# A change to a kernel

A Trainium2 kernel in raw Bass. Each change is traced through the code before it is run; then its result is given, and at the end why.

## The inputs

From the reference program:

~~~python
D_MODEL = 1024
BATCH = 1
SEQ = 256
DEPTH = 2
MIX_WIDTH = D_MODEL
M_HEADS = 4
M_HEAD_DIM = (MIX_WIDTH // 2) // M_HEADS
M_WIDTH = M_HEADS * M_HEAD_DIM
A_HEADS = 8
A_HEAD_DIM = (MIX_WIDTH - M_WIDTH) // A_HEADS
A_WIDTH = A_HEADS * A_HEAD_DIM
D_FF = 4 * D_MODEL
CONV_WIDTH = 5
M_CHUNK = 64
DILATED_PATTERNS = ((128, 1), (512, 4), (2048, 16))
BAND_BLOCK = 64
ROPE_THETA = 10000.0
NORM_EPS = 1e-6
NEG_INF = -1e30
IN_SPLITS = (M_WIDTH, M_WIDTH, M_WIDTH, M_WIDTH, 2 * M_HEADS, 2 * M_HEADS, A_WIDTH, A_WIDTH, A_WIDTH)
IN_WIDTH = 4 * M_WIDTH + 4 * M_HEADS + 3 * A_WIDTH
N_MIXERS = 2
POOL_WINDOWS = (2, 4, 8, 16)
POOL_GROUPS = len(POOL_WINDOWS)
POOL_GROUP_DIM = D_MODEL // POOL_GROUPS
N_HEADS = 16
N_KV_GROUPS = 4
HEADS_PER_GROUP = N_HEADS // N_KV_GROUPS
HEAD_DIM = D_MODEL // N_HEADS
Q_DIM = N_HEADS * HEAD_DIM
KV_DIM = N_KV_GROUPS * HEAD_DIM
N_BRANCHES = 3
IN_PROJ_DIM = Q_DIM + 2 * N_BRANCHES * KV_DIM + N_BRANCHES * N_HEADS
CMP_STRIDE = 16
def setup_inputs(seed=0):
    out = dict(first_inputs(seed))
    for name, value in second_inputs(seed + 1).items():
        if name != "x":
            out[name + "_2"] = value
    return out
def setup_inputs(seed=0):
    import zlib
    import numpy as np
    out = dict(_drawn_inputs(seed))
    spreads = {}
    factors = {'gate_i_b': 8.0,
     'head_norm_g': 3.848,
     'nsa_pe_k_2': 8.0,
     'nsa_w1_k_2': 3.085,
     'nsa_w2_k_2': 3.171,
     'nsa_pe_v_2': 3.909}
    for name, (base, spread) in spreads.items():
        noise = np.random.default_rng([zlib.crc32(name.encode()), seed]).standard_normal(out[name].shape)
        drawn = base * np.exp(spread * noise) if base else spread * noise
        out[name] = __import__('jax').numpy.asarray(drawn.astype(out[name].dtype))
    for name, factor in factors.items():
        out[name] = (out[name] * factor).astype(out[name].dtype)
    return out
~~~

## The kernel

This version passes the check below. Parts that the changes do not touch are left out, as marked.

~~~python
import contextlib
import math
from contextlib import ExitStack
from dataclasses import dataclass
import numpy as np
import concourse.bass as bass
from concourse import mybir
F32 = mybir.dt.float32
F32R = mybir.dt.float32r
I32 = mybir.dt.int32
ALU = mybir.AluOpType
ACT = mybir.ActivationFunctionType
AX = mybir.AxisListType
P = 128
S = 256
D = 1024
KB = D // P
# ... lines 18 to 76 left out
        self.last = (None, 0)
class Signal:
    def __init__(self, sem, order=None):
        self.sem, self.order = sem, order
        self.n, self.count, self.at, self.more, self.key = 0, 0, {}, {}, None
        self.told = {}
        self.begun = self.ended = None
    def up(self, *key, by=1):
        self.count += 1
        key = key or (f"event {self.count}",)
        by += self.more.get(key, 0)
        self.n += by
        self.at[key] = self.n
        self.key = key
        if self.order is not None:
            self.order.last = (self.sem, self.n)
        return self.sem, by
    def of(self, *key):
        if key in self.told:
            other, event = self.told[key]
            return other.sem, other.at.get(event, 0)
        return self.sem, self.at.get(key, 0)
    def tell(self, key, other, *event):
        self.told[key] = other, event
    def mark(self, *key):
        self.at[key] = self.n
# ... lines 103 to 107 left out
        self.begun, self.key = self.n, None
    def second_side(self):
        self.ended, self.n, self.key = (self.n, self.key), self.begun, None
    def join(self):
        n, key = self.ended
# ... lines 113 to 118 left out
    def then_inc(self, sem, by):
        return self
class Counting:
    def one(self, *a, **k):
        return Blank()
    wait_ge = dma_start = matmul = transpose = activation = tensor_tensor = one
# ... lines 125 to 138 left out
    def wait_ge(self, sem, value):
        if value > self.seen.get(sem, 0):
            self.e.wait_ge(sem, value)
            self.seen[sem] = value
# ... lines 143 to 150 left out
        last = [s.order.last if s.order is not None else None for s in self.signals]
# ... lines 152 to 200 left out
class Banks:
    def __init__(self, psum, emptied):
        self.psum, self.emptied = psum, emptied
        self.of = {}
        self.restart()
    def restart(self):
        self.n, self.use = 0, {}
    def hold(self, e, b, *use):
        before = self.use.get(b)
# ... lines 210 to 212 left out
        self.use[b] = use
        self.of[use] = b
        return self.psum[:, b, :]
    def note(self, b, *use):
        self.use[b] = use
    def settle(self, *use):
        self.n, self.use = 0, {b: use for b in range(8)}
    def take(self, e, *use):
        b = self.n % 4
        self.n += 1
        return self.hold(e, b, *use)
    def next(self, e, *use):
        return self.hold(e, self.n % 4, *use)
    def get(self, *use):
        return self.psum[:, self.of[use], :]
# ... lines 228 to 233 left out
    def cols(key, a):
        n = a.shape[1]
        kk = 4 if n > 256 else 8
        for k0 in range(0, KB, kk):
            add((*key, k0 // kk), a[k0 * P:(k0 + kk) * P], kk, n)
# ... lines 239 to 267 left out
    for kind in ("k", "v"):
# ... lines 269 to 281 left out
def build(nc, d, out, tables):
    at, cons_cols, units, place = tables
    dense = len(units) - N_EXP * d["experts"].shape[1]
    with ExitStack() as ctx:
        def sem(name):
            return ctx.enter_context(nc.semaphore(name))
        def sb(name, cols, dt=F32, rows=P):
            return ctx.enter_context(nc.sbuf_tensor(name, [rows, cols], dt))
        psum = ctx.enter_context(nc.psum_tensor("psum", [P, 8, 512], F32))
# ... lines 291 to 298 left out
        HTH = sb("HTH", 8 * S, F32R)[:].rearrange("p (b j s) -> p b j s", b=2, j=4)
        HTL = sb("HTL", 8 * S, F32R)[:].rearrange("p (b j s) -> p b j s", b=2, j=4)
        XA = XT[:].rearrange("p (h k s) -> p h k s", h=2, k=KB)
        XTH, XTL = XA[:, 0], XA[:, 1]
        XP = XT[:].rearrange("p (k s) -> p k s", k=KB)
        XM = XT[:].rearrange("p (k s h) -> p h k s", k=KB, h=2)
# ... lines 305 to 316 left out
        filled, used = Signal(sem("s_filled")), Signal(sem("s_used"))
        a_order, v_order = Order(), Order()
        a_bank, a_done = Signal(sem("s_a_bank"), a_order), Signal(sem("s_a_done"), a_order)
        v_bank, v_done = Signal(sem("s_v_bank"), v_order), Signal(sem("s_v_done"), v_order)
        high, low = Signal(sem("s_high")), Signal(sem("s_low"))
        p_done = Signal(sem("s_p_done"))
        banks = Banks(psum, (a_bank, v_bank))
# ... lines 324 to 329 left out
        ident = C("ident")
# ... lines 331 to 351 left out
        def A(a, n):
            return AR[:, a:a + n]
        def two(r):
            return r.rearrange("p (t n) -> p t n", t=2)
        def tile(t):
            return slice(t * P, t * P + P)
# ... lines 358 to 372 left out
        def hi_lo(u):
            k, n = units[u]
            h = (u % NHL) * UNIT
            return [t[:, h:h + k * n].rearrange("p (k n) -> p k n", k=k) for t in (HI, LO)]
        def split_hi(e, n=1):
            for u in range(e.u, min(e.u + n, len(units))):
                m = units[u][0] * units[u][1]
                h = (u % NHL) * UNIT
                e.wait_ge(*landed(u))
                e.wait_ge(*used.of(u - NHL))
                e.activation(HI[:, h:h + m], slot(u), ACT.Copy).then_inc(*high.up(u))
            e.u += n
        def split_lo(e, n=1):
            for u in range(e.u, min(e.u + n, len(units))):
                m = units[u][0] * units[u][1]
                h = (u % NHL) * UNIT
                e.wait_ge(*high.of(u))
                e.tensor_tensor(LO[:, h:h + m], slot(u), HI[:, h:h + m].bitcast(F32),
                                ALU.subtract).then_inc(*low.up(u))
            e.u += n
        def products(e, out_ap, pairs, start, stop):
            for n, (a, b) in enumerate(pairs):
                ins = e.matmul(out_ap, lhsT=a, rhs=b, start=start and n == 0,
                               stop=stop and n == len(pairs) - 1)
            return ins
        def next_units(e, key, n):
            assert place[key] == e.u, (key, e.u)
            e.u += n
            return range(e.u - n, e.u)
        def col_part(e, use, t, u, i, last, kinds, a, x_ready):
            hv, lv = hi_lo(u)
# ... lines 404 to 407 left out
            if kinds[t] == P:
                xh, xl = [z[:, i * kk:i * kk + kk, a:a + P] for z in
                          ((XTH, XTL) if u < dense else (XM[:, 0], XM[:, 1]))]
                first = [(z[:, k], hv[:, k, :]) for k in range(kk) for z in (xh, xl)]
            else:
                xh = XP[:, i * kk:i * kk + kk, 2 * a:2 * a + P]
                first = [(xh[:, k], hv[:, k, :]) for k in range(kk)]
            e.wait_ge(*high.of(u))
            products(e, bank[:, 0:n], first, i == 0, False)
            e.wait_ge(*low.of(u))
            ins = products(e, bank[:, 0:n], [(xh[:, k], lv[:, k, :]) for k in range(kk)], False, last)
            if t == len(kinds) - 1:
                ins.then_inc(*used.up(u))
# ... lines 421 to 424 left out
        def cols(e, use, key, kinds, x_ready, swap=0, at=None, mid=None):
            nt = len(kinds)
            kk = units[place[(*key, 0)]][0]
            n = KB // kk
            for t in range(nt):
                banks.hold(e, at[t], *use, t) if at else banks.take(e, *use, t)
            for i in range(n):
                u, = next_units(e, (*key, i), 1)
                for t in range(nt):
                    col_part(e, use, t, u, i, i == n - 1, kinds, (t ^ swap) * P, x_ready)
                if mid and i in mid:
                    mid[i]()
        def cols_by_tile(e, use, key, kinds, x_ready, swap=0, at=None, between=None):
            nt = len(kinds)
            n = KB // units[place[(*key, 0)]][0]
            for t in range(nt):
                banks.hold(e, at[t], *use, t) if at else banks.take(e, *use, t)
            us = next_units(e, (*key, 0), n)
            for t in range(nt):
                for i, u in enumerate(us):
# ... lines 445 to 450 stand in the diff
                e.wait_ge(*w)
            e.wait_ge(*high.of(u))
            for nh in range(2):
                products(e, banks.get(*use, t, nh), [
                    (z[:, hb, 2 * i + k, tile(t)], hv[:, k, half(nh)]) for k in range(2)
                    for z in ((HTH, HTL) if kinds[t] == P else (HTH,))], first and i == 0, False)
            e.wait_ge(*low.of(u))
            for nh in range(2):
# ... lines 459 to 461 left out
                if (t, nh) == (len(kinds) - 1, 1):
                    ins.then_inc(*used.up(u))
# ... lines 464 to 467 left out
        def rows(e, use, key, hb, acc, first, stop, kinds, h_ready):
# ... lines 469 to 476 left out
            us = next_units(e, (*key, 0), n)
# ... lines 478 to 485 left out
        def x_ready(name):
            return lambda t, k: [v_bank.of(name, "cols", t, k // 4 * 4)]
        def few(e, use, key, x_ready):
# ... lines 489 to 491 left out
            hv, lv = hi_lo(u)
# ... lines 493 to 495 left out
            e.wait_ge(*high.of(u))
            products(e, bank[0:n, 0:S], [(hv[:, i, :], z[:, i, :]) for i in range(KB)
                                         for z in (XTH, XTL)], True, False)
            e.wait_ge(*low.of(u))
            ins = products(e, bank[0:n, 0:S], [(lv[:, i, :], XTH[:, i, :]) for i in range(KB)],
                           False, True)
            ins.then_inc(*used.up(u))
            filled.tell(use, used, u)
        def few_evict(e, use, key):
# ... lines 505 to 507 left out
            e.activation(TG[0:n, :], banks.get(*use)[0:n, 0:S], ACT.Copy).then_inc(*a_bank.up(*use))
# ... lines 509 to 526 left out
        def turn_rows(e, name, t, src, ready, wait=0, rest=1, b=None):
# ... lines 528 to 537 left out
        def cols_hi(e, name, t):
            for k0 in range(0, KB, 4):
                e.wait_ge(*filled.of(name, "cols", t, k0))
                e.wait_ge(*a_order.last)
                e.activation(XTH[:, k0:k0 + 4, tile(t)],
                             banks.get(name, "cols", t, k0).rearrange("p (k s) -> p k s", k=4),
                             ACT.Copy).then_inc(*a_done.up(name, "cols", t, k0))
        def cols_lo(e, name, t):
            for k0 in range(0, KB, 4):
                e.wait_ge(*a_done.of(name, "cols", t, k0))
                e.wait_ge(*v_order.last)
                e.tensor_tensor(XTL[:, k0:k0 + 4, tile(t)],
                                banks.get(name, "cols", t, k0).rearrange("p (k s) -> p k s", k=4),
                                XTH[:, k0:k0 + 4, tile(t)].bitcast(F32),
                                ALU.subtract).then_inc(*v_bank.up(name, "cols", t, k0))
# ... lines 553 to 695 left out
        def att_turned(e, a, n):
# ... lines 697 to 701 left out
            e.activation(a.PT2[:, n % 2, 0:m], banks.get(a.name, "t", n)[:, 0:m],
                         ACT.Copy).then_inc(*a_bank.up(a.name, "t", n))
# ... lines 704 to 745 left out
        def rope(e, src, dst, nh, cos, sin, tmp, src_at, *use):
# ... lines 747 to 759 left out
            e.tensor_tensor(o1, o1, t[:, :, 32:64], ALU.subtract).then_inc(*v_done.up())
            e.wait_ge(*v_order.last)
            e.tensor_tensor(o2, o2, t[:, :, 0:32], ALU.add).then_inc(*v_done.up("rope", *use))
        def project_out_tensor(e, use, key, y_ready, tile1):
            for nh in range(2):
                cols_by_tile(e, (use, nh), (key, nh), BOTH, y_ready, at=[BA[nh], BA[2 + nh]],
                             between=tile1 if nh == 0 else None)
# ... lines 767 to 779 left out
                *v_bank.up(use, "down", t, nh))
        BOTH = P, P
        GS = A(4096, 2048).rearrange("p (b t n) -> p b t n", b=2, t=2)
        GG, HS = two(A(10752, 1024)), two(A(2048, 512))
# ... lines 784 to 790 stand in the diff
                cols(e, (use, "up", c), (key, "up", c), kinds, ready, swap)
            if gated:
                cols(e, (use, "gate", c), (key, "gate", c), kinds, ready, swap)
        def net_up_scalar(e, use, c, n, kinds, gated):
            hb = c % 2
            for t, kind in enumerate(kinds):
# ... lines 797 to 803 stand in the diff
        def net_gate_scalar(e, use, c, kinds):
            if PACK in kinds:
                t = len(kinds) - 1
                e.wait_ge(*filled.of(use, "gate", c, t))
                e.wait_ge(*a_order.last)
                e.activation(GG[:, c % 2, :], banks.get(use, "gate", c, t),
                             ACT.Copy).then_inc(*a_bank.up(use, "gate", c, t))
        def net_up_vector(e, use, c, n, kinds, gated):
            hb = c % 2
            for t, kind in enumerate(kinds):
# ... lines 814 to 818 left out
                if gated:
                    e.wait_ge(*filled.of(use, "gate", c, t))
                    e.tensor_tensor(g, g, banks.get(use, "gate", c, t)[:, 0:n],
                                    ALU.mult).then_inc(*v_bank.up(use, "gate", c, t))
                else:
# ... lines 824 to 829 stand in the diff
                    e.wait_ge(*a_bank.of(use, "up", c, t))
                    e.wait_ge(*a_bank.of(use, "gate", c, t))
                    for g, src in enumerate((GS[:, hb, t, :], GG[:, hb, :])):
                        for j in range(4):
                            o = (g * 4 + j) * PACK
                            ins = e.matmul(bank[:, o:o + PACK], lhsT=src[:, tile(j)], rhs=C("pairs"),
                                           start=True, stop=True)
                else:
                    e.wait_ge(*(v_bank if gated else v_done).of(use, "gate", c, t))
# ... lines 839 to 846 stand in the diff
                if kind == PACK:
                    e.wait_ge(*a_order.last)
                    e.activation(HS[:, hb, :], bank[:, 0:256], ACT.Silu).then_inc(
                        *a_done.up(use, "silu", c, t))
                else:
                    if c >= 2:
                        e.wait_ge(*filled.of(use, "downed", c - 2))
                    e.wait_ge(*a_order.last)
                    e.activation(HTH[:, hb, 0:nb, tile(t)],
                                 bank[:, 0:n].rearrange("p (j s) -> p j s", j=nb),
                                 ACT.Copy).then_inc(*a_done.up(use, "turn", c, t))
            between()
            if PACK in kinds:
                t = len(kinds) - 1
                e.wait_ge(*v_bank.of(use, "turn", c, t))
                if c >= 2:
                    e.wait_ge(*filled.of(use, "downed", c - 2))
# ... lines 864 to 871 stand in the diff
                    e.wait_ge(*a_done.of(use, "silu", c, t))
                    e.wait_ge(*v_order.last)
                    e.tensor_tensor(HS[:, hb, :], HS[:, hb, :], bank[:, 256:512],
                                    ALU.mult).then_inc(*v_bank.up(use, "turn", c, t))
                else:
                    xh = HTH[:, hb, 0:nb, tile(t)]
                    e.wait_ge(*a_done.of(use, "turn", c, t))
                    e.wait_ge(*v_order.last)
                    e.tensor_tensor(HTL[:, hb, 0:nb, tile(t)],
                                    bank[:, 0:n].rearrange("p (j s) -> p j s", j=nb),
                                    xh.bitcast(F32), ALU.subtract).then_inc(
                        *v_bank.up(use, "turn", c, t))
            between()
            if PACK in kinds:
                t = len(kinds) - 1
                hi, lo = packed_cols(hb, t)
                e.wait_ge(*a_done.of(use, "turn", c, t))
# ... lines 889 to 897 stand in the diff
            rows(e, (use, "down"), (key, "down", c), c % 2, acc, c == 0, c == last, kinds, ready)
            filled.tell((use, "downed", c), used, place[(key, "down", c, 0)] + n - 1)
        def net_tensor(e, use, key, chunks, kinds, gated, acc, ready, swap=0, tile1=None, mid=None):
            n = len(chunks)
            for c in range(n):
                net_up_tensor(e, use, key, c, kinds, gated, ready, swap, tile1)
                if mid and c in mid:
                    mid[c]()
# ... lines 906 to 915 stand in the diff
                n += 1
            return n
        def net_scalar(e, use, key, chunks, kinds, gated, tile1=None, mid=None):
            n, nt = len(chunks), len(kinds)
            if kinds == (PACK,):
                return few_scalar(e, use, key, chunks, mid)
            for c in range(n):
# ... lines 923 to 929 left out
                else:
                    split_hi(e, k)
                    net_up_scalar(e, use, c, chunks[c][1], kinds, gated)
                if gated:
                    split_hi(e, parts_of((key, "gate", c)))
                if mid and c in mid:
                    mid[c]()
                if gated:
                    net_gate_scalar(e, use, c, kinds)
                d = parts_of((key, "down", c - 2)) if c >= 2 else 0
# ... lines 940 to 949 stand in the diff
            n, kinds, early = len(chunks), (PACK,), 0
            for c in range(n):
                split_hi(e, parts_of((key, "up", c)) - early)
                net_up_scalar(e, use, c, chunks[c][1], kinds, True)
                split_hi(e, parts_of((key, "gate", c)))
# ... lines 955 to 969 left out
        def net_vector(e, use, key, chunks, kinds, gated, tile1=None, mid=None):
# ... lines 971 to 973 left out
            for c in range(n):
# ... lines 975 to 981 left out
                if gated:
                    split_lo(e, parts_of((key, "gate", c)))
                net_up_vector(e, use, c, chunks[c][1], kinds, gated)
                if nt == 2 and c == 0 and not gated:
                    split_lo(e, k - 1)
                if mid and c in mid:
                    mid[c]()
                d = parts_of((key, "down", c - 2)) if c >= 2 else 0
# ... lines 990 to 999 stand in the diff
            n, kinds, early = len(chunks), (PACK,), 0
            for c in range(n):
                split_lo(e, parts_of((key, "up", c)) - early)
                split_lo(e, parts_of((key, "gate", c)))
# ... lines 1004 to 1017 left out
        PADW = S + 4
        pad = A(0, 8 * PADW).rearrange("p (b s) -> p b s", b=8)
        kz = A(2080, 2048).rearrange("p (b h s) -> p b h s", b=4, h=2)
        qk = A(2080, 2048).rearrange("p (b s) -> p b s", b=8)
        mv, mo = two(A(4128, 1024)), two(A(5152, 1024))
        aq, ak = two(A(6176, 1024)), two(A(7200, 1024))
        qks = two(A(0, 2048))
        av = two(A(8224, 1024))
        qT = A(9248, 1024).rearrange("p (b s) -> p b s", b=4)
        Y = two(A(10272, 2048))
        W2 = two(A(12320, 2048))
        W4 = A(12320, 2048).rearrange("p (t n) -> p t n", t=4)
        PT2 = two(A(14368, 1024))
# ... lines 1031 to 1049 stand in the diff
            e.wait_ge(s_cons, 16)
            e.wait_ge(*v_done.of("forget", l))
            up, lo, on = C("upper"), C("lower"), C("ones")
            for t, dr, pairs in ((0, 0, [(up, 0)]), (1, 0, [(on, 0), (up, 1)]),
                                 (1, 1, [(lo, 1)]), (0, 1, [(lo, 0), (on, 1)])):
                for n, (m, s) in enumerate(pairs):
# ... lines 1056 to 1130 left out
        def hybrid_tensor(e, l, x_at):
            n1, n2, yn = f"n1.{l}", f"n2.{l}", f"y.{l}"
            xr = x_ready(n1)
            if l == 0:
                idle_first(e, 3)
            turn_rows(e, n1, 0, lambda k: ROWS[:, 0, tile(k)], rows_of(n1, 0), rest=l)
            def second_rows():
                turn_rows(e, n1, 1, lambda k: ROWS[:, 1, tile(k)], rows_of(n1, 1), wait=l, rest=l, b=BA[0])
            if l == 0:
# ... lines 1140 to 1151 stand in the diff
            idle(e, 1)
            scores_tensor(e, l)
            cols(e, ("ak", l), ("ak", l), BOTH, xr, mid={0: lambda: ml_turn_tensor(e, l, 0),
                                                      1: lambda: ml_gather_tensor(e, l, 0)})
            spread_sums_tensor(e, l, 1)
            idle(e, 1)
            cols(e, ("av", l), ("av", l), BOTH, xr, mid={0: lambda: ml_turn_tensor(e, l, 1),
# ... lines 1159 to 1169 left out
            def y_tile(t):
                ready = v_done.of("scaled", l), v_bank.of(("att", l), "y", 0, t, 0)
                turn_rows(e, yn, t, lambda k: Y[:, t, tile(k)], lambda nh: [ready[nh]], rest=1)
            y_tile(0)
            project_out_tensor(e, ("po", l), f"out{l}", x_ready(yn), lambda: y_tile(1))
            turn_rows(e, n2, 0, lambda k: ROWS[:, 0, tile(k)], rows_of(n2, 0))
            net_tensor(e, f"ff{l}", f"ff{l}", UP_CHUNKS, BOTH, False, BA, x_ready(n2),
                       tile1=lambda: turn_rows(e, n2, 1, lambda k: ROWS[:, 1, tile(k)],
                                               rows_of(n2, 1), wait=1, b=BA[0]))
        def evict(e, use, t, dst, n=512, f=ACT.Copy):
# ... lines 1180 to 1193 stand in the diff
            e.wait_ge(*a_order.last)
            e.activation(q4, q4, ACT.Silu).then_inc(*a_done.up("silu", l, part))
        def forget_scalar(e, l):
            ab, ex, ln = (two(sm(16, "forget", i)) for i in range(3))
# ... lines 1198 to 1223 left out
        def ml_turned(e, l, n):
            k0, k1 = ML_KEYS[n]
            m = 2 * (k1 - k0)
            for hp in range(2):
# ... lines 1228 to 1231 left out
                e.activation(PT2[:, hp, 0:m], banks.get("mt", l, n, hp)[:, 0:m],
                             ACT.Copy).then_inc(*a_bank.up("mt", l, n, hp))
        def hybrid_scalar(e, l, x_at):
# ... lines 1235 to 1243 left out
                rms_squares(e, n1, 1, x_at)
            rms_root(e, n1, 1)
            if l == 0:
                split_hi(e, AHEAD)
# ... lines 1248 to 1266 stand in the diff
            for t in range(2):
                evict(e, ("mo", l), t, mo[:, t, :], f=ACT.Sigmoid)
            split_hi(e, 2)
            silu_scalar(e, l, 1)
# ... lines 1271 to 1282 left out
            for t in range(2):
                e.wait_ge(*filled.of("qT", l, t))
                e.wait_ge(*a_order.last)
                e.activation(qT[:, :, tile(t)],
                             banks.get("qT", l, t).rearrange("p (k s) -> p k s", k=4),
                             ACT.Copy).then_inc(*a_bank.up("qT", l, t))
            ml_turned(e, l, 2)
            for t in range(2):
# ... lines 1291 to 1293 left out
                e.activation(kz[0:64, :, 0, tile(t)],
                             banks.get("kz", l, t).rearrange("p (k s) -> p k s", k=4)[0:64],
                             ACT.Copy).then_inc(*a_bank.up("kz", l, t))
# ... lines 1297 to 1313 left out
        def conv_vector(e, l, part, hf):
            for j in range(part * 4 + hf * 2, part * 4 + hf * 2 + 2):
                e.wait_ge(*a_bank.of("pad", l, part, 1))
# ... lines 1317 to 1320 left out
                for k in range(1, 5):
                    e.wait_ge(*v_order.last)
                    e.scalar_tensor_tensor(
                        qk[:, j, :], pad[:, j, k:k + S], cw[:, l, j, k:k + 1], qk[:, j, :], ALU.mult,
                        ALU.add).then_inc(*v_done.up("conv", l, part, hf, j, k))
            v_done.mark("conv", l, part, hf)
        def gates_vector(e, l):
# ... lines 1328 to 1347 left out
            e.scalar_tensor_tensor(LF, f, 0.0, ln, ALU.min,
                                   ALU.subtract).then_inc(*v_done.up("forget", l))
        def sums_vector(e, l):
# ... lines 1351 to 1355 left out
            e.tensor_tensor(CC, G[:, :, 0:8], BB, ALU.subtract).then_inc(*v_done.up("cc", l))
# ... lines 1357 to 1360 left out
        def ml_weigh(e, l, n):
# ... lines 1362 to 1379 left out
            e.tensor_tensor(en, nm, BB[:, qt, dr * 4:dr * 4 + 4],
                            ALU.subtract).then_inc(*v_done.up("ml_en", l, n))
# ... lines 1382 to 1455 left out
        def hybrid_vector(e, l, source):
# ... lines 1457 to 1475 left out
            e.memset(pad[:, :, 0:2], 0.0).then_inc(*v_done.up())
            e.wait_ge(*v_order.last)
            e.memset(pad[:, :, PADW - 2:PADW], 0.0).then_inc(*v_done.up("padded", l))
# ... lines 1479 to 1574 left out
        def pool_scalar(e):
# ... lines 1576 to 1579 left out
            for kp in range(2):
                e.wait_ge(*filled.of("px", 1, kp))
                e.wait_ge(*a_order.last)
                e.activation(PX[:, kp * 4:kp * 4 + 4, tile(1)],
                             banks.get("px", 1, kp).rearrange("p (k s) -> p k s", k=4),
                             ACT.Copy).then_inc(*a_bank.up("px", 1, kp))
# ... lines 1586 to 1635 left out
        HID = A(15360, 128)
# ... lines 1637 to 1668 left out
        def compress_tensor(e, kind, hf):
# ... lines 1670 to 1677 left out
            e.wait_ge(*low.of(u))
# ... lines 1679 to 1682 left out
            if hf:
                ins.then_inc(*used.up(u))
                filled.tell(("hid", kind), used, u)
        def compress2_tensor(e, kind):
# ... lines 1687 to 1690 left out
            e.wait_ge(*low.of(u))
            for n in range(2):
                ins = e.matmul(bank[:, 0:64], lhsT=HID, rhs=w2[n], start=n == 0, stop=n == 1)
            ins.then_inc(*used.up(u))
# ... lines 1695 to 1724 left out
        def sparse_tensor(e):
            xr = x_ready("l1")
# ... lines 1727 to 1762 left out
        def blocks_scalar(e, kind):
# ... lines 1764 to 1767 left out
            e.activation(CBH[:, kind, :, 60:62], pe3, ACT.Copy).then_inc(*a_done.up("pe", kind))
            for gp in range(2):
                for hv, _, src in block_views(kind, gp):
                    e.wait_ge(*filled.of("blocks", kind, gp))
                    e.wait_ge(*a_order.last)
                    e.activation(hv, src, ACT.Copy).then_inc(*a_done.up("blocks", kind, gp))
        def block_views(kind, gp):
            pv = banks.get("blocks", kind, gp).rearrange("p (g n r c) -> p g n r c", g=2, n=16, r=8)
            out = []
            for c in range(2):
                ps = slice(64 * c, 64 * c + 64)
                for a in range(2):
                    hv, lv = [z[ps, kind, 8 * a:8 * a + 8, gp * 30:gp * 30 + 30].rearrange(
# ... lines 1781 to 1783 left out
        def sparse_scalar(e):
# ... lines 1785 to 1790 left out
            for t in range(2):
                for kind in range(2):
                    for h in range(2):
                        e.wait_ge(*filled.of("kvc", 2, t))
                        e.wait_ge(*a_order.last)
                        e.activation(
# ... lines 1797 to 1799 left out
                            ACT.Copy).then_inc(*(a_bank.up("kvc", 2, t) if (kind, h) == (1, 1)
                                                 else a_done.up()))
                a_done.tell(("kcd", t), a_bank, "kvc", 2, t)
            for t in range(2):
                for k0 in (0, 4):
                    e.wait_ge(*filled.of("nqT", t, k0))
                    e.wait_ge(*a_order.last)
                    e.activation(NqT[:, k0:k0 + 4, tile(t)],
                                 banks.get("nqT", t, k0).rearrange("p (k s) -> p k s", k=4),
                                 ACT.Copy).then_inc(*a_bank.up("nqT", t, k0))
# ... lines 1810 to 1813 left out
            for kind in range(2):
                for t in range(2):
# ... lines 1816 to 1818 left out
                    e.activation(KZ[kind][0:64, :, 0, tile(t)],
                                 banks.get("KZ", kind, t).rearrange("p (k s) -> p k s", k=4)[0:64],
                                 ACT.Copy).then_inc(*a_bank.up("KZ", kind, t))
# ... lines 1822 to 1827 left out
            def hidden(kind):
                hv = HID.rearrange("p (g n) -> p g n", g=4)[:, :, 0:15]
# ... lines 1830 to 1838 left out
            def turn_c(qt):
                e.wait_ge(*filled.of("tc", qt))
                e.wait_ge(*a_order.last)
                e.activation(PTC[:, qt, 0:512], banks.get("tc", qt), ACT.Copy).then_inc(
# ... lines 1843 to 1852 left out
        def blocks_vector(e, kind):
# ... lines 1854 to 1856 left out
            e.tensor_tensor(CBL[:, kind, :, 60:62], pe3, CBH[:, kind, :, 60:62].bitcast(F32),
                            ALU.subtract).then_inc(*v_done.up())
            for gp in range(2):
                for i, (hv, lv, src) in enumerate(block_views(kind, gp)):
                    e.wait_ge(*a_done.of("blocks", kind, gp))
                    e.wait_ge(*v_order.last)
                    e.tensor_tensor(lv, src, hv.bitcast(F32), ALU.subtract).then_inc(
                        *(v_bank.up("blocks", kind, gp) if i == 3 else v_done.up()))
        def hidden_vector(e, kind):
            pc = sm(1, "pc")
            bank = banks.get("hid", kind)
            hv = HID.rearrange("p (g n) -> p g n", g=4)[:, :, 0:15]
# ... lines 1869 to 1881 left out
        def hidden_silu(e, kind):
            hv = HID.rearrange("p (g n) -> p g n", g=4)[:, :, 0:15]
# ... lines 1884 to 1909 left out
        def weigh_c_vector(e, qt):
# ... lines 1911 to 1921 left out
            e.tensor_tensor(w3, w3, bc3(mx, 32), ALU.subtract).then_inc(*v_done.up("wc", qt))
# ... lines 1923 to 1956 left out
        def sparse_heads(e, kind, qt):
# ... lines 1958 to 1964 left out
            for hb in range(2):
                y = NTM[:, 0:512] if kind else NY[:, qt, half(hb)]
                e.wait_ge(*v_order.last)
                e.tensor_tensor(
                    y.rearrange("p (h c) -> p h c", h=8),
                    banks.get("nsa", "y", kind, qt, hb).rearrange("p (h c) -> p h c", h=8),
                    bc3(L[:, hb * 8:hb * 8 + 8], 64), ALU.mult).then_inc(
                    *v_bank.up("nsa", "y", kind, qt, hb))
                if kind:
                    e.wait_ge(*v_order.last)
                    e.tensor_tensor(NY[:, qt, half(hb)], NY[:, qt, half(hb)], y,
                                    ALU.add).then_inc(*v_done.up("ny", qt, hb))
# ... lines 1977 to 2109 left out
        def fetched_hi(e, name, t, w):
            for k0 in range(0, KB, 4):
# ... lines 2112 to 2114 left out
                e.activation(XM[:, 0, k0:k0 + 4, t * P:t * P + w], bank[:, :, 0:w],
                             ACT.Copy).then_inc(*a_done.up(name, "cols", t, k0))
        def fetched_lo(e, name, t, w):
            for k0 in range(0, KB, 4):
                bank = banks.get(name, "cols", t, k0).rearrange("p (k s) -> p k s", k=4)
                xh, xl = (XM[:, i, k0:k0 + 4, t * P:t * P + w] for i in range(2))
                e.wait_ge(*a_done.of(name, "cols", t, k0))
                e.wait_ge(*v_order.last)
                e.tensor_tensor(xl, bank[:, :, 0:w], xh.bitcast(F32),
                                ALU.subtract).then_inc(*v_bank.up(name, "cols", t, k0))
# ... lines 2125 to 2172 left out
        def turn_lists_scalar(e, x, side):
# ... lines 2174 to 2176 left out
            e.activation(PB[:, x % 2, 0:nt, :],
                         banks.get("lists", x, side)[:, 0:nt * S].rearrange("p (t n) -> p t n", t=nt),
                         ACT.Copy).then_inc(*a_bank.up("lists", x, side))
        def scatter_scalar(e, x, st, acc, side):
            for nh in range(2):
                e.wait_ge(*expert_done(x))
                e.wait_ge(*a_order.last)
                e.activation(YE[:, st, half(nh)], psum[:, acc[nh], :],
                             ACT.Copy).then_inc(*a_bank.up("ye", x, st, side, nh))
# ... lines 2186 to 2229 left out
        def route_vector(e):
# ... lines 2231 to 2241 left out
            e.tensor_copy(LG, two(banks.get(*turned)[:, 0:16])).then_inc(*v_bank.up(*turned))
# ... lines 2243 to 2258 left out
            e.tensor_tensor(CMB, LG, bc3(mx, 8), ALU.subtract).then_inc(*v_done.up("shifted"))
# ... lines 2260 to 2262 left out
            e.scalar_tensor_tensor(KEY, bank[:, 16:24], 8.0, idx, ALU.mult,
                                   ALU.subtract).then_inc(*v_done.up())
# ... lines 2265 to 2303 left out
        def slots_vector(e, x, side):
            w = WIDTH[0 if side == "first" else side][x]
            for t in range(2):
                e.wait_ge(*v_order.last)
                e.tensor_scalar(PL[:, x % 2, t, 0:w], C("iota")[:, 0:w], AT[:, t, x:x + 1], -1.0,
                                ALU.subtract, ALU.is_equal).then_inc(
# ... lines 2310 to 2508 left out
~~~

## The check

Each version is built for the chip and then run in the instruction-level simulator with its race detector on. The run must end, and the outputs must be finite and agree with the reference within bounds. A version can fail by a data race, a semaphore race, a deadlock, NaN or inf, wrong values, a read of memory that it has not written, or a refusal by the build. The simulator fills memory that was never written with NaN and refuses most reads of bytes that still belong to an earlier tile. The race detector takes semaphore waits and drains, with what follows from them, as order. Queue order serves between TensorE's matmuls and transposes, except in the row-tile case below; on another engine it does not order a compute instruction's write after an earlier compute instruction's read, whatever the distance. It also counts as data races, when nothing orders them, two engines on one PSUM bank and 32-partition quadrant, reads included; two matmuls from different row tiles of one tiling mode into one bank and quadrant; and two Pool instructions in which different Q7 cores both read or both write the same 16 partitions, the cores being counted from each operand's start partition. A wait on an engine's compute instruction covers its earlier compute instructions. Most reads of SBUF or PSUM bytes last written under another tensor's name are refused, padding included.

## Change 1, to the kernel above

~~~diff
--- before.py
+++ after.py
@@ -445,6 +445,35 @@
                     col_part(e, use, t, u, i, i == n - 1, kinds, (t ^ swap) * P, x_ready)
                 if t == 0 and between:
                     between()
+        def across(e, use, key, x_ready):
+            for b in range(2):
+                banks.take(e, *use, b)
+            n = units[place[(*key, 0)]][0]
+            us = next_units(e, (*key, 0), KB // n)
+            for i, u in enumerate(us):
+                hv, lv = hi_lo(u)
+                last = i == len(us) - 1
+                for t in range(2):
+                    for w in x_ready(t, n * (i + 1) - 1):
+                        e.wait_ge(*w)
+                e.wait_ge(*high.of(u))
+                for b in range(2):
+                    for j in range(2):
+                        products(e, banks.get(*use, b)[:, j * S:j * S + S],
+                                 [(hv[:, k, tile(b * 2 + j)], z[:, i * n + k, :]) for k in range(n)
+                                  for z in (XTH, XTL)], i == 0 and j == 0, False)
+                e.wait_ge(*low.of(u))
+                for b in range(2):
+                    for j in range(2):
+                        ins = products(e, banks.get(*use, b)[:, j * S:j * S + S],
+                                       [(lv[:, k, tile(b * 2 + j)], XTH[:, i * n + k, :])
+                                        for k in range(n)], False, last and j == 1)
+                    if b:
+                        ins.then_inc(*used.up(u))
+                        if last:
+                            filled.tell((*use, b), used, u)
+                    elif last:
+                        ins.then_inc(*filled.up(*use, b))
         def row_part(e, use, t, u, i, kb, hb, first, stop, kinds, h_ready):
             hv, lv = hi_lo(u)
             for w in h_ready:
@@ -784,7 +813,11 @@
         def packed_cols(hb, t):
             a = t * P
             return HTH[:, hb, 0:4, a:a + PACK], HTH[:, hb, 0:4, a + PACK:a + P]
+        def still(c, gated):
+            return c >= 1 and not gated
         def net_up_tensor(e, use, key, c, kinds, gated, ready, swap, tile1=None):
+            if still(c, gated):
+                return across(e, (use, "up", c), (key, "up", c), ready)
             if len(kinds) == 2 and c == 0:
                 cols_by_tile(e, (use, "up", c), (key, "up", c), kinds, ready, swap, between=tile1)
             else:
@@ -797,7 +830,10 @@
                 f = ACT.Copy if kind == PACK else ACT.Silu if gated else ACT.Relu
                 e.wait_ge(*filled.of(use, "up", c, t))
                 if c >= 2:
-                    e.wait_ge(*filled.of(use, "turn", c - 2, len(kinds) - 1))
+                    if still(c - 2, gated):
+                        e.wait_ge(*v_done.of(use, "turn", c - 2, t))
+                    else:
+                        e.wait_ge(*filled.of(use, "turn", c - 2, len(kinds) - 1))
                 e.wait_ge(*a_order.last)
                 e.activation(GS[:, hb, t, 0:n], banks.get(use, "up", c, t)[:, 0:n],
                              f).then_inc(*a_bank.up(use, "up", c, t))
@@ -824,6 +860,8 @@
                     e.tensor_tensor(g, g, g, ALU.mult).then_inc(*v_done.up(use, "gate", c, t))
         def net_turn_tensor(e, use, c, n, kinds, gated):
             hb = c % 2
+            if still(c, gated):
+                return
             for t, kind in enumerate(kinds):
                 bank = banks.take(e, use, "turn", c, t)
                 if kind == PACK:
@@ -839,8 +877,18 @@
                     for j in range(n // P):
                         ins = e.transpose(bank[:, tile(j)], GS[:, hb, t, tile(j)], ident)
                 ins.then_inc(*filled.up(use, "turn", c, t))
-        def net_turn_scalar(e, use, c, n, kinds, between):
+        def net_turn_scalar(e, use, c, n, kinds, between, gated=True):
             hb, nb = c % 2, n // P
+            if still(c, gated):
+                for b in range(2):
+                    e.wait_ge(*v_done.of(use, "gate", c, b))
+                    if c >= 2:
+                        e.wait_ge(*filled.of(use, "downed", c - 2))
+                    e.wait_ge(*a_order.last)
+                    e.activation(HTH[:, hb, 2 * b:2 * b + 2, :],
+                                 GS[:, hb, b, :].rearrange("p (j s) -> p j s", j=2),
+                                 ACT.Copy).then_inc(*a_done.up(use, "turn", c, b))
+                return between()
             for t, kind in enumerate(kinds):
                 bank = banks.get(use, "turn", c, t)
                 e.wait_ge(*filled.of(use, "turn", c, t))
@@ -864,8 +912,18 @@
                 e.wait_ge(*a_order.last)
                 e.activation(packed_cols(hb, t)[0], HS[:, hb, :].rearrange("p (j s) -> p j s", j=4),
                              ACT.Copy).then_inc(*a_done.up(use, "turn", c, t))
-        def net_turn_vector(e, use, c, n, kinds, between):
+        def net_turn_vector(e, use, c, n, kinds, between, gated=True):
             hb, nb = c % 2, n // P
+            if still(c, gated):
+                for b in range(2):
+                    xh = HTH[:, hb, 2 * b:2 * b + 2, :]
+                    e.wait_ge(*a_done.of(use, "turn", c, b))
+                    e.wait_ge(*v_order.last)
+                    e.tensor_tensor(HTL[:, hb, 2 * b:2 * b + 2, :],
+                                    GS[:, hb, b, :].rearrange("p (j s) -> p j s", j=2),
+                                    xh.bitcast(F32), ALU.subtract).then_inc(
+                        *v_done.up(use, "turn", c, b))
+                return between()
             for t, kind in enumerate(kinds):
                 bank = banks.get(use, "turn", c, t)
                 if kind == PACK:
@@ -889,9 +947,9 @@
                 e.wait_ge(*v_order.last)
                 e.tensor_tensor(lo, HS[:, hb, :].rearrange("p (j s) -> p j s", j=4), hi.bitcast(F32),
                                 ALU.subtract).then_inc(*v_done.up(use, "low", c, t))
-        def net_down_tensor(e, use, key, c, last, acc, kinds):
-            ready = [(v_bank if kind == P else v_done).of(use, "turn" if kind == P else "low", c, t)
-                     for t, kind in enumerate(kinds)]
+        def net_down_tensor(e, use, key, c, last, acc, kinds, gated):
+            ready = [(v_done if still(c, gated) or kind != P else v_bank).of(
+                use, "turn" if kind == P else "low", c, t) for t, kind in enumerate(kinds)]
             n = 0
             while (key, "down", c, n) in place:
                 n += 1
@@ -906,10 +964,10 @@
                 if c >= 1:
                     net_turn_tensor(e, use, c - 1, chunks[c - 1][1], kinds, gated)
                 if c >= 2:
-                    net_down_tensor(e, use, key, c - 2, n - 1, acc, kinds)
+                    net_down_tensor(e, use, key, c - 2, n - 1, acc, kinds, gated)
             net_turn_tensor(e, use, n - 1, chunks[n - 1][1], kinds, gated)
-            net_down_tensor(e, use, key, n - 2, n - 1, acc, kinds)
-            net_down_tensor(e, use, key, n - 1, n - 1, acc, kinds)
+            net_down_tensor(e, use, key, n - 2, n - 1, acc, kinds, gated)
+            net_down_tensor(e, use, key, n - 1, n - 1, acc, kinds, gated)
         def parts_of(key):
             n = 0
             while (*key, n) in place:
@@ -940,10 +998,11 @@
                 one = min(d, 1) if PACK in kinds else 0
                 if c >= 1:
                     net_turn_scalar(e, use, c - 1, chunks[c - 1][1], kinds,
-                                    lambda: split_hi(e, one))
+                                    lambda: split_hi(e, one), gated)
                 split_hi(e, d - one)
             one = 1 if PACK in kinds else 0
-            net_turn_scalar(e, use, n - 1, chunks[n - 1][1], kinds, lambda: split_hi(e, one))
+            net_turn_scalar(e, use, n - 1, chunks[n - 1][1], kinds, lambda: split_hi(e, one),
+                            gated)
             split_hi(e, parts_of((key, "down", n - 2)) - one)
             split_hi(e, parts_of((key, "down", n - 1)) - (1 if nt == 2 else 0))
         def few_scalar(e, use, key, chunks, mid):
@@ -990,10 +1049,11 @@
                 one = min(d, 1) if PACK in kinds else 0
                 if c >= 1:
                     net_turn_vector(e, use, c - 1, chunks[c - 1][1], kinds,
-                                    lambda: split_lo(e, one))
+                                    lambda: split_lo(e, one), gated)
                 split_lo(e, d - one)
             one = 1 if PACK in kinds else 0
-            net_turn_vector(e, use, n - 1, chunks[n - 1][1], kinds, lambda: split_lo(e, one))
+            net_turn_vector(e, use, n - 1, chunks[n - 1][1], kinds, lambda: split_lo(e, one),
+                            gated)
             split_lo(e, parts_of((key, "down", n - 2)) - one)
             split_lo(e, parts_of((key, "down", n - 1)) - (1 if nt == 2 else 0))
         def few_vector(e, use, key, chunks, mid):
@@ -1031,19 +1091,19 @@
         HM = Y[:, :, 0:512]
         TM = A(15392, 768)
         CT = TM[0:8, 512:768]
-        raw = [two(A(12320, 1024)), two(A(13344, 1024))]
+        raw = two(A(12320, 1024))
         cw = PR("cw").rearrange("p (l b k) -> p l b k", l=2, b=8)
         G, LF, CC, BB = (two(sm(n, "gate", i)) for i, n in enumerate((32, 16, 16, 16)))
         ML = [(dr, qt) for dr in range(2) for qt in range(2)]
         ML_KEYS = ((0, P), (0, S), (0, S), (P, S))
         ML_OUT = [BA[i] for i in (2, 0, 1, 0)]
-        def pad_tensor(e, l, part):
-            for t in range(2):
-                bank = banks.take(e, "pad", l, part, t)
-                e.wait_ge(*a_bank.of("raw", l, part, t))
+        def pad_tensor(e, l):
+            for t in range(2):
+                bank = banks.take(e, "pad", l, 0, t)
+                e.wait_ge(*a_bank.of("raw", l, 0, t))
                 for j in range(4):
-                    ins = e.transpose(bank[:, tile(j)], raw[part][:, t, tile(j)], ident)
-                ins.then_inc(*filled.up("pad", l, part, t))
+                    ins = e.transpose(bank[:, tile(j)], raw[:, t, tile(j)], ident)
+                ins.then_inc(*filled.up("pad", l, 0, t))
         def sums_tensor(e, l):
             bank = banks.take(e, "sums", l)
             ct = bank[:, 0:16].rearrange("p (t g) -> p t g", t=2)
@@ -1140,12 +1200,11 @@
                 idle_first(e, 6)
                 second_rows()
             cols_by_tile(e, ("raw", l, 0), ("qk", l, 0), BOTH, xr, between=second_rows if l else None)
-            cols(e, ("raw", l, 1), ("qk", l, 1), BOTH, xr)
+            across(e, ("raw", l, 1), ("qk", l, 1), xr)
             few(e, ("gates", l), ("gates", l), xr)
-            pad_tensor(e, l, 0)
+            pad_tensor(e, l)
             cols(e, ("mv", l), ("mv", l), BOTH, xr,
                  mid={0: lambda: few_turn(e, ("gates", l), ("gates", l))})
-            pad_tensor(e, l, 1)
             cols(e, ("mo", l), ("mo", l), BOTH, xr, mid={0: lambda: sums_tensor(e, l),
                                                       1: lambda: turn_sums_tensor(e, l)})
             cols(e, ("aq", l), ("aq", l), BOTH, xr, mid={0: lambda: spread_sums_tensor(e, l, 0)})
@@ -1180,14 +1239,23 @@
             e.wait_ge(*filled.of(*use, t))
             e.wait_ge(*a_order.last)
             e.activation(dst, banks.get(*use, t)[:, 0:n], f).then_inc(*a_bank.up(*use, t))
-        def pad_scalar(e, l, part):
-            for t in range(2):
-                e.wait_ge(*filled.of("pad", l, part, t))
+        def pad_scalar(e, l):
+            for t in range(2):
+                e.wait_ge(*filled.of("pad", l, 0, t))
                 e.wait_ge(*v_done.of("padded", l))
                 e.wait_ge(*a_order.last)
-                e.activation(pad[:, part * 4:part * 4 + 4, 2 + t * P:2 + t * P + P],
-                             banks.get("pad", l, part, t).rearrange("p (b s) -> p b s", b=4),
-                             ACT.Copy).then_inc(*a_bank.up("pad", l, part, t))
+                e.activation(pad[:, 0:4, 2 + t * P:2 + t * P + P],
+                             banks.get("pad", l, 0, t).rearrange("p (b s) -> p b s", b=4),
+                             ACT.Copy).then_inc(*a_bank.up("pad", l, 0, t))
+        def pad_across(e, l):
+            for b in range(2):
+                e.wait_ge(*filled.of("raw", l, 1, b))
+                e.wait_ge(*v_done.of("padded", l))
+                e.wait_ge(*a_order.last)
+                e.activation(pad[:, 4 + 2 * b:6 + 2 * b, 2:2 + S],
+                             banks.get("raw", l, 1, b).rearrange("p (b s) -> p b s", b=2),
+                             ACT.Copy).then_inc(*a_bank.up("raw", l, 1, b))
+                a_bank.mark("pad", l, 1, b)
         def silu_scalar(e, l, part):
             q4 = qk[:, part * 4:part * 4 + 4, :]
             e.wait_ge(*v_done.of("conv", l, part, 1))
@@ -1248,19 +1316,17 @@
             cols_hi(e, n1, 1)
             split_hi(e)
             for t in range(2):
-                evict(e, ("raw", l, 0), t, raw[0][:, t, :])
+                evict(e, ("raw", l, 0), t, raw[:, t, :])
             split_hi(e, 3)
-            for t in range(2):
-                evict(e, ("raw", l, 1), t, raw[1][:, t, :])
+            pad_across(e, l)
             split_hi(e)
             few_evict(e, ("gates", l), ("gates", l))
-            pad_scalar(e, l, 0)
+            pad_scalar(e, l)
             split_hi(e)
             forget_scalar(e, l)
             split_hi(e)
             for t in range(2):
                 evict(e, ("mv", l), t, mv[:, t, :])
-            pad_scalar(e, l, 1)
             split_hi(e)
             silu_scalar(e, l, 0)
             split_hi(e)
~~~

### Trace

1. The hunks in order.
   - `across` is new. It takes two scratch banks, uses weights as `lhsT` and XTH/XTL as `rhs`, and increments `used` and `filled`.
   - `still(c, gated)` is new, and `net_up_tensor` sends chunks c >= 1 of an ungated net to `across`.
   - `net_up_scalar` waits on `v_done` "turn" c-2 instead of `filled` "turn" for such chunks.
   - `net_turn_tensor` returns early, taking no bank.
   - `net_turn_scalar` and `net_turn_vector` fill HTH/HTL from GS by feature pair.
   - `net_down_tensor` takes `gated` and picks `v_done` or `v_bank`. Its calls and the turn calls pass `gated`.
   - `raw` shrinks to `A(12320, 1024)`.
   - `pad_tensor` and `pad_scalar` lose `part`.
   - `pad_across` evicts the raw part 1 banks straight into `pad`, then marks ("pad", l, 1, b).
   - In the hybrid streams, raw part 1 uses `across`, and the part 1 pad calls go.

2. Shapes in `across`. The units hold kk = 4 row blocks for 512 columns, so `n` = 4 and there are two units. `tile(b * 2 + j)` covers columns 0:128 to 384:512. The output is [128 features, 256 tokens] at columns `j * S`, so two outputs fill the 2 KiB bank exactly. `rhs` is `z[:, i * n + k, :]` with row blocks 0..3, then 4..7. This is legal for TensorE: SBUF operands, PSUM output, at most 512 columns. It needs 512-column chunks. `UP_CHUNKS` is left out, but `GS` and `HTH` hold 512 features per chunk.

3. Does the shared bank lose a partial sum? For bank b at i = 0, j = 0, the first matmul has start set. The Trainium skill's PSUM page says this clears the bits of the whole bank on the written quadrants, and that a later matmul without it overwrites where the bit is clear. Here j = 1 has `start` False (`i == 0 and j == 0`), so its first product overwrites columns 256:512 and its later ones add. At i = 1 neither half starts. The column sets are disjoint and M = 128 covers all four quadrants. Stop is set only on j = 1, and that flag has no effect on the bits. The sums are right.

4. Inputs of `across`. `x_ready(t, 3)` gives cols group 0 and `x_ready(t, 7)` gives group 4, for both t, before the full-width `rhs` read. `cols_lo` runs after `cols_hi` through `a_done`, so the `v_bank` wait covers XTH and XTL. High and low weight waits precede their products. `swap` is dropped, but the printed ungated net leaves it at 0.

5. Completion signals. At the last unit, bank 0 gets `filled.up(*use, b)` on its last j = 1 matmul. Bank 1 gets `used.up(u)`, and `filled.tell` redirects the key. Each final matmul carries one increment. While ScalarE reads bank 0, TensorE writes another bank. Matmuls complete in program order, so bank 1's signal covers everything before it.

6. Bank rotation, taking up0 as banks 0,1. Then `turn_rows` for tile 1 has 2,3; up1 has 0,1; turn0 has 2,3; up2 has 0,1; up3 has 2,3; up4 has 0,1. Up2 needs the eviction of up1, which ScalarE does at c = 1. Up3 needs `v_bank` turn 0, from VectorE's c = 1 trip. Up4 needs the up2 eviction, from c = 2. No turn key is left as the owner of a bank without an emptier. The inside of `hold` is left out.

7. Values in GS. ScalarE's relu goes to `GS[:, hb, t, 0:n]` from bank t, and VectorE squares it in place and raises `v_done` "gate" c,t. `net_turn_scalar` waits on that for each b and writes `HTH[:, hb, 2 * b:2 * b + 2, :]`. GS half b holds feature blocks 2b and 2b+1 by 256 tokens, which is the same layout. HTL takes GS minus HTH after `a_done` "turn". `row_part` reads `z[:, hb, 2 * i + k, tile(t)]`, features on partitions, as before.

8. Is GS overwritten too early? At c = 3, `still(1, False)` holds, and the wait is `v_done` (use, "turn", 1, t), VectorE's last read of that half. ScalarE's own earlier read is closed by `a_order.last`. At c = 2 the wait is on `filled` turn 0, which exists. Each half uses its own index, so b and t agree.

9. Is HTH overwritten too early? For c >= 2 the `filled.of(use, "downed", c - 2)` wait stands in the new branch. At c = 1 the removed wait was on the turn transposes. The new chain runs from gate 1 to `a_bank` up 1 to the completion of up 1, which covers TensorE reads from any earlier net. HTL's write follows `a_done`, hence the same chain.

10. The `ready` entries now mean feature halves, not token tiles. Could the down product for tile 0 read blocks 2,3 after waiting only for entry 0? The body of `rows` is left out, so both orders are tested.
    - If every entry is waited on, it closes.
    - If only entry t is waited on, unit i = 0 needs blocks 0,1 only, which entry 0 covers.
    - Unit i = 1 comes after TensorE has waited on `low.of(u)` for unit 0. VectorE issues that split after `net_turn_vector` of the same chunk: at trip c+2 in the middle, or after the last turn for n-1.
    - A wait on that split covers both HTL writes, and each HTL write waited for its HTH write.
    
    Both orders are covered.

11. Deadlock in the net, middle trip c = 4. ScalarE's up 4 waits for VectorE's turn 2, issued in VectorE's trip 3 after ScalarE's turn 2 in its trip 3. ScalarE's turn 3 waits for gate 3 and downed 1. Down 1 is TensorE's trip 3, with weights split in trip 3. In the final trip, turn n-1 needs downed n-3, already split and issued in trip n-1. No cycle appears.

12. Pad path. Raw part 1, bank b, half j is channel block 2b+j. `pad[:, 4 + 2 * b:6 + 2 * b, 2:2 + S]` puts it in block 4+2b+j, where the transposes used to put it. `up` precedes `mark("pad", l, 1, b)`, so `conv_vector`'s `a_bank.of("pad", l, part, 1)` resolves to the second write. The bank's owner key ("raw", l, 1, b) is the one incremented.

13. `pad_across` needs `v_done` "padded" before one `split_hi` and `few_evict`, earlier than the old first need. If VectorE split the unit of that `split_hi` before its memsets, this would deadlock. Lines 1457 to 1475 are left out, so this stays unresolved. The memsets need only the old users of `pad` to be finished. Their own waits also order old VectorE accesses, and for the writes of `pad_across` the raw fill orders TensorE's.

14. Removed names. `raw[1]` has no printed reader left, and `raw[:, t, tile(j)]` is written by `evict` under `a_bank` ("raw", l, 0, t), which `pad_tensor` waits on. The printed calls of the changed helpers match. `few_scalar` and `few_vector` calls keep `gated=True`, so `still` is False there. `across` consumes two units, as `cols` did, so the split counts agree.

15. No fault follows from the printed lines. The riskiest new access is the down product's read of HTH/HTL blocks 2,3, closed by VectorE's turn coming before `split_lo` and by `e.wait_ge(*low.of(u))`. The remaining risk is the unseen place of the pad memsets and the hidden chunk widths. The forecast is a pass.

Verdict before the run: it passes the check (chance of passing: 82 in 100).

### Result

The version passed the check. It also gave the right result on a Trainium2 chip.

## Why change 1 passed

A near version failed with a data race:

~~~text
PsumBankConflict: PSUM bank conflict (core 0): PE WRITE(psum) and the earlier Activation READ(psum) both use PSUM bank 1, partitions 0-31, and nothing orders them: the earlier instruction is Activation instruction #24 and engine PE is only synchronized with Activation instructions through #23.
Prior Instruction I-25222 : ACT Activation wait:S[s_a_bank]>=5 out=[dt.float32@AR_set+2:[[16160, 128], [260, 4], [1, 128]]] in=[dt.float32@psum_set+512:[[4096, 128], [1, 512]], 0, 1, 0] func=ActivationFunctionType.Copy  update:S[s_a_bank]++1
[cut]
~~~

From that version to this one:

~~~diff
--- before.py
+++ after.py
@@ -1100,9 +1100,9 @@
         def pad_tensor(e, l):
             for t in range(2):
-                bank = banks.take(e, "pad", l, t)
+                bank = banks.take(e, "pad", l, 0, t)
                 e.wait_ge(*a_bank.of("raw", l, 0, t))
                 for j in range(4):
                     ins = e.transpose(bank[:, tile(j)], raw[:, t, tile(j)], ident)
-                ins.then_inc(*filled.up("pad", l, t))
+                ins.then_inc(*filled.up("pad", l, 0, t))
         def sums_tensor(e, l):
             bank = banks.take(e, "sums", l)
@@ -1242,9 +1242,9 @@
         def pad_scalar(e, l):
             for t in range(2):
-                e.wait_ge(*filled.of("pad", l, t))
+                e.wait_ge(*filled.of("pad", l, 0, t))
                 e.wait_ge(*v_done.of("padded", l))
                 e.wait_ge(*a_order.last)
                 e.activation(pad[:, 0:4, 2 + t * P:2 + t * P + P],
-                             banks.get("pad", l, t).rearrange("p (b s) -> p b s", b=4),
+                             banks.get("pad", l, 0, t).rearrange("p (b s) -> p b s", b=4),
                              ACT.Copy).then_inc(*a_bank.up("pad", l, 0, t))
         def pad_across(e, l):
~~~

The place most easily broken is the bookkeeping of who empties a bank. `Banks` remembers an owner key, and `Signal.of` is `self.at.get(key, 0)`: a key nobody incremented yields a wait for 0, which `wait_ge` drops. This rule is in the code; the body of `hold` that uses it is left out.

Here `banks.take(e, "pad", l, 0, t)` has the same key as `a_bank.up("pad", l, 0, t)`, so the bank's next user waits for ScalarE's eviction. The near version took the bank under `("pad", l, t)` while ScalarE incremented `("pad", l, 0, t)`, the key the convolution needs. Fill and read still matched, so only reuse lost its wait.

The message fits. The prior instruction writes `AR_set+2` with row step 260: the pad copy for t = 0, reading bank 1. Its wait for 5 counts two part 0 evictions, two part 1 evictions and `few_evict`. PE was ordered only through #23, by the printed call order the `few_evict` activation. The PE write is not named; likely it is the gates turn inside `mv`, the third take after the pad pair: the two `mv` banks, 3 and 0, come between, and the rotation then returns to bank 1.

The Trainium skill's PSUM page says such a collision raises an error on the chip and can spoil the read. The passing version also ran correctly on a chip.

The trace in hindsight. The forecast was right. Step 12 came nearest, checking the owner key of the `across` banks, and step 3 closed the shared accumulation bank. The key on which the near version failed, the part 0 pad bank, was never compared with its increment: step 6 covers only the net, and step 14 says just that the printed calls match. The result settles step 13's doubt: the "padded" wait causes no deadlock. It also bears out the 512-column width assumed in step 2. Steps 2, 6, 10 and 13 named their left-out lines; step 14's claim about the `few_scalar` and `few_vector` calls also rests on lines not printed.

To carry over. When a change edits the key under which a PSUM bank is taken, or drops an index from it, compare it with the key that the evicting engine increments; with a lookup that defaults to 0, a mismatch silently removes the reuse wait.
